# A change to a kernel

A Trainium2 kernel in raw Bass. Each change is traced through the code before it is run; then its result is given, and at the end why.

## The inputs

From the reference program:

~~~python
D_MODEL = 2048
BATCH = 1
SEQ = 256
DEPTH = 1
CHUNK = 64
EPS = 1e-6
N_MOD = 9
D_FF = 5632
SSD_D_INNER = 2048
SSD_HEAD_DIM = 64
SSD_HEADS = SSD_D_INNER // SSD_HEAD_DIM
SSD_GROUPS = 8
SSD_STATE = 128
SSD_CONV = 4
SSD_XBC = SSD_D_INNER + 2 * SSD_GROUPS * SSD_STATE
ATT_HEADS = 16
ATT_KV_HEADS = 4
ATT_HEAD_DIM = 128
ATT_WIDTH = ATT_HEADS * ATT_HEAD_DIM
ATT_KV_WIDTH = ATT_KV_HEADS * ATT_HEAD_DIM
IDX_HEADS = 16
IDX_HEAD_DIM = 64
TOPK_MAX = 256
Q_BLOCK = 128
ALIBI_MAX_BIAS = 8.0
N_BRANCH = 2
IN_SPLITS = (SSD_D_INNER, SSD_XBC, SSD_HEADS, ATT_WIDTH, ATT_KV_WIDTH, ATT_KV_WIDTH,
             IDX_HEADS * IDX_HEAD_DIM, IDX_HEAD_DIM, IDX_HEADS, N_BRANCH * D_MODEL)
D_IN_PROJ = sum(IN_SPLITS)
kernel_name = 'hybrid_ssd_dsa_macaron_block'
~~~

The reference program's inputs, by name, type and shape:

~~~text
x: float32 [1, 256, 2048]
c: float32 [1, 2048]
positions: int32 [1, 256]
w_ada: float32 [1, 2048, 18432]
b_ada: float32 [1, 18432]
norm_ffn1: float32 [1, 2048]
ffn1_w1: float32 [1, 2048, 5632]
ffn1_w3: float32 [1, 2048, 5632]
ffn1_w2: float32 [1, 5632, 2048]
norm_mix: float32 [1, 2048]
w_in: float32 [1, 2048, 14448]
ssd_conv_w: float32 [1, 4, 4096]
ssd_conv_b: float32 [1, 4096]
ssd_dt_bias: float32 [1, 32]
ssd_a_log: float32 [1, 32]
ssd_d: float32 [1, 32]
ssd_norm: float32 [1, 2048]
q_norm: float32 [1, 128]
k_norm: float32 [1, 128]
w_br_ssd: float32 [1, 2048, 2048]
w_br_att: float32 [1, 2048, 2048]
w_out: float32 [1, 2048, 2048]
norm_ffn2: float32 [1, 2048]
ffn2_w1: float32 [1, 2048, 5632]
ffn2_w3: float32 [1, 2048, 5632]
ffn2_w2: float32 [1, 5632, 2048]
~~~

## The kernel

This version passes the check below. Parts that the changes do not touch are left out, as marked.

~~~python
from contextlib import ExitStack
import numpy as np
import concourse.bass as bass
from concourse import mybir
F32 = mybir.dt.float32
F32R = mybir.dt.float32r
I32 = mybir.dt.int32
ALU = mybir.AluOpType
ACT = mybir.ActivationFunctionType
AX = mybir.AxisListType
P = 128
T = 256
HALF = T // P
D = 2048
KT = D // P
FF = 5632
NB = 512
FBLK = FF // NB
QB = D // NB
UNIT = 2 * NB
UPB = KT // 2
# ... lines 22 to 24 left out
EPS = 1e-6
CHUNK = 64
N_MOD = 9
ADA_COLS = 1024
ADA_RING = 4
# ... lines 30 to 36 stand in the diff
ADA_MIX = ADA_FIRST + ADA_PEELED + TRIPS
ADA_MIXED = 3
ADA_MERGE = ADA_MIX + ADA_MIXED
ADA_FFN2 = ADA_MERGE + QB - 1
SSD_H = 32
# ... lines 42 to 62 left out
class At:
    def __init__(self, n0, per=0, trip=0):
        self.n0, self.per, self.trip = n0, per, trip
    def __add__(self, k):
        return At(self.n0 + k, self.per, self.trip)
    def slot(self, ring):
        assert self.per % ring == 0
        return self.n0 % ring
    def count(self, each=1, plus=0):
        n = self.n0 // each + plus
        if self.per == 0:
            return n
        assert self.per % each == 0
        return self.trip * (self.per // each) + n
def build(nc, x, c, positions, w_ada, b_ada, norm_ffn1, ffn1_w1, ffn1_w3, ffn1_w2, norm_mix, w_in,
# ... lines 78 to 82 left out
    def place(name, offset, shape, dt=F32):
        return nc.alloc_sbuf_tensor_at(name, [P, *shape], dt, offset=origin + offset)
    def region(size):
        at = base[0]
        base[0] += (size + 31) // 32 * 32
        return at
    KB = 1024
# ... lines 90 to 92 left out
    xT_hi = place("xT_hi", region(KT * T * 4), [KT, T], F32R)
    xT_lo = place("xT_lo", region(KT * T * 4), [KT, T], F32R)
    xT_raw = place("xT_raw", base[0] - KT * T * 4, [KT, T])
# ... lines 96 to 99 left out
    vecT = place("vecT", region(114 * 4), [114])
    convT = place("convT", region(128 * 4), [128])
    badaT = place("badaT", region(144 * 4), [144])
    modT = place("modT", region(144 * 4), [144])
    cact = place("cact", region(KT * 4), [KT])
    ident = place("ident", region(P * 4), [P])
    upper = place("upper", region(P * 4), [P])
    ones = place("ones", region(P * 4), [P])
    scale_col = place("scale_col", region(KT * 4), [KT])
# ... lines 109 to 117 left out
    dt_bias = place("dt_bias", region(SSD_H * 4), [SSD_H])
    a_exp = place("a_exp", region(SSD_H * 4), [SSD_H])
    skip = place("skip", region(SSD_H * 4), [SSD_H])
# ... lines 121 to 143 left out
    ada_acc = [place("ada_acc0", at_temp + 16 * KB, [ADA_COLS]), place("ada_acc1", at_temp + 40 * KB, [ADA_COLS])]
# ... lines 145 to 148 left out
    norm_tmp = place("norm_tmp", at_temp + 20 * KB, [2, 2, T])
# ... lines 150 to 153 left out
    pos_row = place("pos_row", at_temp + 38 * KB, [T], I32)
    pos_col = place("pos_col", at_temp + 39 * KB, [HALF], I32)
# ... lines 156 to 192 left out
    gate_mix = place("gate_mix", at_temp + 8 * KB, [QB, NB])
    gates = (gate_ffn, gate_mix, gate_ffn)
    gate_dram = nc.dram_tensor("gate_rows", (3, KT, P), F32).ap()
    h_dram = nc.dram_tensor("h_spill", (P, HALF, D), F32).ap()
    psum = ctx.enter_context(nc.psum_tensor("psum", [P, 8, NB], F32))
    def sem(name):
        return ctx.enter_context(nc.semaphore(name))
    raw_in = [sem(f"raw_in{k}") for k in range(RAW)]
    hi_ready = sem("hi_ready")
    split_ready = sem("split_ready")
    unit_done = sem("unit_done")
# ... lines 204 to 209 stand in the diff
    c_in = sem("c_in")
    c_turned = sem("c_turned")
    c_ready = sem("c_ready")
    x_in = sem("x_in")
    consts = sem("consts")
# ... lines 215 to 219 left out
    staged = sem("staged")
# ... lines 221 to 225 left out
    scale_ready = sem("scale_ready")
    xn_turned = sem("xn_turned")
    xm_ready = sem("xm_ready")
    xhi_ready = sem("xhi_ready")
    xlo_ready = sem("xlo_ready")
# ... lines 231 to 245 left out
    pos_in = sem("pos_in")
# ... lines 247 to 263 left out
    a_exp_ready = sem("a_exp_ready")
# ... lines 265 to 312 left out
    FRONT = MIX + UPB
    FRONT_COLS = SSD_H + G0 - KI0
    FRONT_KT = KT // 2
    FRONT_UNITS = range(FRONT, FRONT + 2)
# ... lines 317 to 329 left out
    ffn_base = [0, MEND + UPB]
    Y_ADDS = [0, (FBLK + QB) * QB]
    Y_MIX = FBLK * QB
    ffn_w = [(ffn1_w1[0], ffn1_w3[0], ffn1_w2[0]), (ffn2_w1[0], ffn2_w3[0], ffn2_w2[0])]
    ffn_norm_col = [16, 48]
# ... lines 335 to 346 stand in the diff
    BODY = 2 * BLOCK
    mod_cols = lambda chunk: slice(chunk * KT, (chunk + 1) * KT)
    def rows_cols(w, row, cols):
        return w[row:row + 2 * P, cols].rearrange("(k p) n -> p k n", p=P)
    def span(start, size):
        return slice(start, start + size) if isinstance(start, int) else bass.ds(start, size)
    def ffn_sources(f, first, i):
        w1, w3, w2 = ffn_w[f]
        if first:
            cols = (slice(0, NB), slice(0, NB), slice(NB, 2 * NB))
            return [rows_cols((w1, w3, w1)[w], 2 * P * j, cols[w]) for w, j in FIRST_ORDER]
        w2_rows = w2[span(i * NB, NB), :]
        cols = span((i + 1) * NB, NB)
# ... lines 360 to 368 left out
    def block_sources(w, cols):
        return [rows_cols(w, 2 * P * u, cols) for u in range(UPB)]
    def merge_sources(b, trip):
        sl = (lambda base: slice(base, base + NB)) if b == 0 else (lambda base: bass.ds(trip * NB + (base + NB), NB))
        parts = block_sources(w_in[0], sl(G0)) + block_sources(w_in[0], sl(G0 + D))
        if b:
            parts += ffn_w2_sources(w_out[0][bass.ds(trip * NB, NB), :])
        return parts + block_sources(w_br_ssd[0], sl(0)) + block_sources(w_br_att[0], sl(0))
    def ada_source(e, k):
        return w_ada[0][k * P:(k + 1) * P, span(e * ADA_COLS, ADA_COLS)]
# ... lines 379 to 386 stand in the diff
        if m.n0 < ffn2:
            return 2 + m.n0 % 2, (m + -merge).count(each=2, plus=landed + 1), m.count(plus=-1)
# ... lines 389 to 398 stand in the diff
        return sum(1 for i in ADA_SHARE if i < m)
    def ada_own(m):
        return m - ada_shared(m)
    def ada_at(i):
        return LATE + i * 5 // 4
    def ada_unit_after(where, w):
        if where == "peeled":
            at = [ada_at(i) for i in range(ADA_PEELED * KT)]
        elif where == "trip":
            at = [6 + 2 * i for i in range(KT)]
        else:
            at = [1 + 2 * i for i in range(KT)]
        return at.index(w) if w in at else None
    def mixed_ada(n):
# ... lines 413 to 415 left out
        at = [1 + 27 * k // 16 for k in range(KT)]
        return (ADA_MIX + i, at.index(w)) if i < ADA_MIXED and w in at else None
    mixed_ada_end = [FRONT_END + 4 * UPB * i + 2 * UPB + 4 for i in range(ADA_MIXED)]
    ADA_SUM_AT = 2 * UPB + 4
# ... lines 420 to 425 left out
    def _(sp):
        def load_unit(n, source):
            s = n.slot(RAW)
            if n.n0 >= RAW:
                sp.wait_ge(split_ready, n.count(plus=1 - RAW))
            sp.dma_start(as2(raw[:, s, :]), source).then_inc(raw_in[s], 16)
        def load_ada(m, source):
            slot, _, free = ada_slot(m)
            if free is not None:
                sp.wait_ge(ada_used, free)
            sp.dma_start(ada_row(slot), source).then_inc(ada_in[slot], 16)
        def load_first(m):
            slot = m % ADA_DEEP
            old = m - ADA_DEEP
            if old in ADA_SHARE:
# ... lines 441 to 449 stand in the diff
            if m in UNIT_LOADS:
                u = UNIT_LOADS.index(m)
                load_unit(At(u), first_sources[u])
        for f in range(2):
            n = ffn_base[f]
            peeled = ffn_sources(f, True, 0) + ffn_sources(f, False, 0) + ffn_sources(f, False, 1)
            for u, source in enumerate(peeled):
                if f or u >= LATE:
                    load_unit(At(n + u), source)
                i = ada_unit_after("peeled", u)
                if i is not None:
                    e, k = divmod(i, KT)
                    e += (ADA_FIRST, ADA_FFN2)[f]
                    if f and i == 0:
                        sp.wait_ge(unit_done, n)
# ... lines 465 to 477 left out
            for n in range(MIX, M0):
                if n in FRONT_UNITS:
                    s = At(n).slot(RAW)
                    rows = slice((n - FRONT) * FRONT_KT * P, (n - FRONT + 1) * FRONT_KT * P)
                    dst = raw[:, s, 0:FRONT_KT * FRONT_COLS].rearrange("p (k n) -> p k n", k=FRONT_KT)
                    sp.wait_ge(split_ready, n + 1 - RAW)
                    sp.dma_start(dst[:, :, 0:SSD_H],
                                 w_in[0][rows, DT0:DT0 + SSD_H].rearrange("(k p) n -> p k n", p=P)).then_inc(front_in[n - FRONT], 16)
                    sp.dma_start(dst[:, :, SSD_H:],
                                 w_in[0][rows, KI0:G0].rearrange("(k p) n -> p k n", p=P)).then_inc(raw_in[s], 16)
# ... lines 488 to 494 left out
            sp.wait_ge(logits_ready, HEADS)
# ... lines 496 to 503 left out
        for q in range(QB):
            cols = slice(q * NB, (q + 1) * NB)
            sp.wait_ge(h_ready, 2 * QB + q + 1)
            sp.dma_start(out[0].rearrange("(s p) d -> p s d", p=P)[:, :, cols], h[:, :, cols]).then_inc(stored, 16)
        sp.wait_ge(stored, 16 * QB)
    @block.gpsimd
    def _(pool):
        nc.gpsimd.memset(ident[:], 0.0).then_inc(consts, 1)
        nc.gpsimd.memset(upper[:], 1.0).then_inc(consts, 1)
        nc.gpsimd.memset(ones[:], 1.0).then_inc(consts, 1)
# ... lines 514 to 520 left out
        def inverse_root(dst, mid, src, size, signal):
            nc.gpsimd.tensor_scalar(mid, src, 1.0 / size, EPS, ALU.mult, ALU.add).then_inc(mean_ready, 1)
            means[0] += 1
            pool.wait_ge(mean_ready, means[0])
            nc.gpsimd.tensor_tensor(dst, mid, mhalf[:, 0:src.shape[-1]], ALU.pow).then_inc(signal, 1)
        def norm(f):
# ... lines 527 to 531 left out
            rows = rstd_row[:].rearrange("p (o t) -> p o t", o=1).broadcast_to((P, 2, T))
            for j in range(UPB):
                pool.wait_ge(staged, UPB * f + j + 1)
                if j >= 2:
                    pool.wait_ge(xlo_ready, UPB * f + j - 1)
                nc.gpsimd.tensor_tensor(norm_tmp[:, j % 2], xT_raw[:, 2 * j:2 * j + 2, :], rows, ALU.mult).then_inc(xm_ready, 1)
        def gate(k):
# ... lines 539 to 541 left out
            pool.dma_start(gates[k][:].rearrange("p q (r n) -> p (q r) n", n=P),
                           gate_dram[k:k + 1].broadcast_to((P, KT, P))).then_inc(gate_ready, 16)
# ... lines 544 to 565 left out
    def _(act):
        done = [0]
        def rows(dst, src):
            act.dma_start(dst, src).then_inc(rows_in, 16)
        act.dma_start(c_row[0:KT, :], c[0].rearrange("(r n) -> r n", n=P)).then_inc(c_in, 16)
        act.wait_ge(c_ready, 1)
        nc.scalar.activation(cact[:], vecT[:, 0:KT], ACT.Silu).then_inc(cact_ready, 1)
        row = 0
        for v, count in ((c, 16), (norm_ffn1, 16), (norm_mix, 16), (norm_ffn2, 16), (ssd_norm, 16),
                         (ssd_conv_b, 32), (q_norm, 1), (k_norm, 1)):
            rows(vecs[row:row + count, :], v[0].rearrange("(r n) -> r n", n=P))
            row += count
# ... lines 578 to 591 stand in the diff
                done[0] += 1
        def cast(n):
            act.wait_ge(raw_in[n.slot(RAW)], n.count(each=RAW, plus=1) * 16)
            if n.n0 >= SPLIT:
                act.wait_ge(unit_done, n.count(plus=1 - SPLIT))
            size = UNIT
            if n.per == 0 and n.n0 in FRONT_UNITS:
# ... lines 599 to 606 stand in the diff
                ins = nc.scalar.activation(y[:, half, cols], h[:, half, cols], ACT.Square,
                                           accum_out=ssum[:, half, q:q + 1])
            ins.then_inc(squares, 1)
        def stage(f, j):
            act.wait_ge(xn_turned, UPB * f + j + 1)
            bank = turn_bank(f, j)
            if f == 0:
                ins = nc.scalar.activation(xT_raw[:, 2 * j:2 * j + 2, :], psum[:, bank, :].rearrange("p (k t) -> p k t", k=2), ACT.Copy)
            else:
                for k in range(2):
                    ins = nc.scalar.activation(xT_raw[:, 2 * j + k, :], psum[:, bank, k * T:(k + 1) * T], ACT.Copy,
                                               scale=scale_col[:, 2 * j + k:2 * j + k + 1])
            ins.then_inc(staged, 1)
        def norm_first():
            act.wait_ge(x_in, 16)
# ... lines 622 to 624 left out
            for half in range(HALF):
                nc.scalar.activation(y[:, half, :], h[:, half, :], ACT.Copy, scale=rstd[:, half:half + 1]).then_inc(xn_ready, 1)
# ... lines 627 to 629 left out
        def turn_tail(f, n):
            for q in range(QB):
# ... lines 632 to 636 left out
                if q == 0:
                    act.wait_ge(scale_ready, SETS + f)
                stage(f, 2 * q)
                cast_units(n + 2 * q + 6)
                stage(f, 2 * q + 1)
        def gate_copy(k):
# ... lines 643 to 653 stand in the diff
                else:
                    for k in range(2):
                        col = mod_cols((0, 3, 6)[f]).start + 2 * j + k
                        ins = nc.scalar.activation(xT_hi[:, 2 * j + k, :], norm_tmp[:, j % 2, k, :], ACT.Identity,
                                                   bias=modT[:, col:col + 1])
                ins.then_inc(xhi_ready, 1)
                if f:
# ... lines 661 to 666 stand in the diff
                ins = nc.scalar.activation(silu_a[:, s, :], psum[:, bank + s, :], ACT.Silu)
            ins.then_inc(silu_ready, 1)
        def act_hi(o, bank=4):
            act.wait_ge(act_turned, o.count(plus=1))
            for j in range(2):
# ... lines 672 to 712 left out
        def conv_in(b):
# ... lines 714 to 721 left out
            for j in range(2):
                src = psum[:, pair(b) + j, :].rearrange("p (k t) -> p k t", k=2)
                nc.scalar.activation(padded[:, b % 2, 2 * j:2 * j + 2, 3:3 + T], src, ACT.Copy)
            channel = {"xs": 0, "b": 16, "c": 24}[kind[b]] + 4 * WBLOCKS[b][1]
            for k in range(4):
                ins = nc.scalar.activation(conv[:, k, :], psum[:, pair(b) + k // 2, (k % 2) * T:(k % 2 + 1) * T],
                                           ACT.Identity, scale=convT[:, 96 + channel + k:97 + channel + k],
                                           bias=vecT[:, 80 + channel + k:81 + channel + k])
            ins.then_inc(pair_read[b % 2], 1)
        def conv_silu(b):
            act.wait_ge(taps, 12 * (b + 1))
            i = WBLOCKS[b][1]
            dst = {"xs": conv, "b": bT, "c": cT}[kind[b]]
            first = 0 if kind[b] == "xs" else 4 * i
            nc.scalar.activation(dst[:, first:first + 4, :], conv[:], ACT.Silu).then_inc(conv_out, 1)
# ... lines 737 to 753 left out
        def front_out():
# ... lines 755 to 761 left out
            nc.scalar.activation(sp_e[:], sp_e[:], ACT.Exp, scale=-1.0).then_inc(dt_exp, 1)
# ... lines 763 to 792 left out
        def q_out(i, j):
            act.wait_ge(head_turned, 1 + 2 * i + j + 1)
            act.wait_ge(q_scale_ready, 1)
            nc.scalar.activation(qT[:, 2 * j:2 * j + 2, :], psum[:, 7, :].rearrange("p (k t) -> p k t", k=2),
                                 ACT.Copy, scale=q_scale[:, 0:1]).then_inc(head_ready, 1)
# ... lines 798 to 804 left out
        def decay_exp(g):
            act.wait_ge(seg_ready, g + 1)
            nc.scalar.activation(decay[:], decay[:], ACT.Exp).then_inc(decay_ready, 1)
# ... lines 808 to 812 left out
        def y_hi_out(g):
            act.wait_ge(y_turned, g + 1)
            for k in range(2):
                ins = nc.scalar.activation(yT_hi[:, 2 * g + k, :], psum[:, 4, k * T:(k + 1) * T], ACT.Copy,
                                           scale=vecT[:, 64 + 2 * g + k:65 + 2 * g + k])
            ins.then_inc(y_hi, 1)
        def probs_exp(a):
            act.wait_ge(logits_ready, a + 1)
            for half in range(HALF):
                ins = nc.scalar.activation(probs[:, a % 2, half, :], probs[:, a % 2, half, :], ACT.Exp,
                                           bias=row_max[:, a % 2, half:half + 1],
# ... lines 824 to 834 left out
        def gate_out(n, b, which):
# ... lines 836 to 838 left out
            dst = (sg0, sg1)[which]
# ... lines 840 to 842 left out
        def merged_hi(b):
            act.wait_ge(merged_turned, b.count(plus=1))
# ... lines 845 to 927 left out
    def _(dve):
        done = [0]
        def sub(n):
            dve.wait_ge(hi_ready, n.count(plus=1))
            size = FRONT_KT * FRONT_COLS if n.per == 0 and n.n0 in FRONT_UNITS else UNIT
            nc.vector.tensor_tensor(w_lo[:, n.slot(SPLIT), 0:size], raw[:, n.slot(RAW), 0:size],
                                    w_hi[:, n.slot(SPLIT), 0:size], ALU.subtract).then_inc(split_ready, 1)
        def sub_units(upto):
            while done[0] < upto:
                sub(At(done[0]))
                done[0] += 1
        def ada_acc_of(e):
            if e.per == 0 and (e.n0 < ADA_FIRST + ADA_PEELED or e.n0 >= ADA_FFN2):
                return ada_acc[e.n0 % 2], True
            return ada_acc[0], False
        def ada_add(m, k):
            slot, landed, _ = ada_slot(m)
            e = At(m.n0 // KT, m.per // KT, m.trip)
            acc, two = ada_acc_of(e)
            dve.wait_ge(ada_in[slot], landed * 16)
# ... lines 948 to 954 stand in the diff
                nc.vector.scalar_tensor_tensor(out=acc[:], in0=src, scalar=cact[:, k:k + 1], in1=acc[:],
                                               op0=ALU.mult, op1=ALU.add).then_inc(ada_used, 1)
        def mod_out(e, bank, sets=1):
# ... lines 958 to 969 stand in the diff
            dve.wait_ge(rows_turned, 1)
            nc.vector.tensor_copy(vecT[:, KT:114], psum[:, 0, KT:114])
            nc.vector.tensor_copy(convT[:], psum[:, 0, 128:256])
            nc.vector.tensor_copy(badaT[:], psum[:, 0, 256:400]).then_inc(cols_ready, 1)
        def position_rows():
            dve.wait_ge(pos_in, 16 * 5)
            dve.wait_ge(cols_ready, 1)
            nc.vector.tensor_scalar(q_scale[:], vecT[:, 112:113], float(HD ** -0.5), None, ALU.mult).then_inc(q_scale_ready, 1)
            nc.vector.tensor_copy(key_pos[:], pos_row[:])
            nc.vector.tensor_copy(query_pos[:], pos_col[:]).then_inc(pos_ready, 1)
            dve.wait_ge(pos_ready, 1)
            nc.vector.tensor_scalar(pos_row[:], pos_row[:], 6, None, ALU.arith_shift_right)
            nc.vector.tensor_scalar(pos_col[:], pos_col[:], 6, None, ALU.arith_shift_right).then_inc(pos_ready, 1)
            dve.wait_ge(pos_ready, 2)
            nc.vector.tensor_copy(key_chunk[:], pos_row[:])
            nc.vector.tensor_copy(query_chunk[:], pos_col[:]).then_inc(pos_ready, 1)
        def sum_squares(f):
            dve.wait_ge(squares, QB * (f + 1))
# ... lines 988 to 1005 stand in the diff
                e, k = divmod(peeled[f], KT)
                e += (ADA_FIRST, ADA_FFN2)[f]
                ada_add(At(e * KT + k), k)
                peeled[f] += 1
        mixed = [MIX]
        def ada_mixed():
            while mixed[0] < done[0]:
                if mixed_ada(mixed[0]):
# ... lines 1014 to 1023 stand in the diff
            dve.wait_ge(xhi_ready, UPB * f + j + 1)
            if f == 0:
                ins = nc.vector.tensor_tensor(xT_lo[:, 2 * j:2 * j + 2, :], norm_tmp[:, j % 2], xT_hi[:, 2 * j:2 * j + 2, :],
                                              ALU.subtract)
            else:
                for k in range(2):
                    col = 2 * j + k
                    ins = nc.vector.scalar_tensor_tensor(out=xT_lo[:, col, :], in0=norm_tmp[:, j % 2, k, :],
# ... lines 1032 to 1072 stand in the diff
            sub_units(first + 2)
            for j in range(UPB):
                if j:
                    lo(f, j - 1)
                    sub_units(first + j + 2)
                    ada_mixed() if f == 1 else ada_peeled(1)
            lo(f, UPB - 1)
        def prod(o, n, bank=2):
            dve.wait_ge(unit_done, n.count())
            dve.wait_ge(silu_ready, o.count(plus=1))
# ... lines 1083 to 1087 left out
        def act_lo(o, bank=4):
            dve.wait_ge(ahi_ready, o.count(plus=1))
# ... lines 1090 to 1162 left out
        def finish(n, adds, k, factor):
            for q in range(QB):
                sub_units(n.n0 + min(2 * q + 4, UPB))
                cols = slice(q * NB, (q + 1) * NB)
# ... lines 1167 to 1189 left out
                nc.vector.tensor_tensor(h[:, :, cols], h[:, :, cols], y[:, :, cols], ALU.add).then_inc(h_ready, 1)
        def pair(b):
            return 2 * (b % 2)
        def conv_tap(b, j):
# ... lines 1194 to 1197 left out
            for k in range(4):
                if j:
                    dve.wait_ge(taps, 12 * b + 4 * (j - 1) + k + 1)
                col = 32 * j + channel + k
                nc.vector.scalar_tensor_tensor(out=conv[:, k, :], in0=padded[:, b % 2, k, j:j + T],
                                               scalar=convT[:, col:col + 1], in1=conv[:, k, :],
                                               op0=ALU.mult, op1=ALU.add).then_inc(taps, 1)
# ... lines 1205 to 1214 left out
        def dt_rest(part):
# ... lines 1216 to 1232 left out
            dve.wait_ge(a_exp_ready, 1)
# ... lines 1234 to 1236 left out
        def cum_out():
# ... lines 1238 to 1240 left out
            nc.vector.tensor_tensor(acum[:, 2, :], psum[:, 4, 64:96], acum[:, 0, :], ALU.add).then_inc(acum_ready, 1)
# ... lines 1242 to 1265 left out
        def ssd_gate(g):
# ... lines 1267 to 1275 left out
            nc.vector.tensor_tensor(yg2[:], psum[:, 7, :].rearrange("p (s n) -> p s n", s=2), yg[:], ALU.add).then_inc(y_step, 1)
# ... lines 1277 to 1290 left out
        def head_sum(i):
            dve.wait_ge(sq_ready, i + 1)
            nc.vector.tensor_reduce(h_sum[:], sq[:].rearrange("p s (k d) -> p (s k) d", d=HD), AX.X, ALU.add).then_inc(head_sums, 1)
# ... lines 1294 to 1343 left out
        def top_out():
# ... lines 1345 to 1348 left out
            nc.vector.tensor_tensor(dist[:], dist[:], score[:], ALU.add).then_inc(dist_ready, 1)
        def logits_out(a):
# ... lines 1351 to 1356 left out
            nc.vector.scalar_tensor_tensor(out=probs[:, a % 2], in0=dist[:], scalar=-slope,
                                           in1=psum[:, 5, :].rearrange("p (s t) -> p s t", s=2),
                                           op0=ALU.mult, op1=ALU.add).then_inc(logit_step, 1)
# ... lines 1360 to 1371 left out
        def merge_ssd(n, b):
            dve.wait_ge(unit_done, n.count())
            dve.wait_ge(pair_read[0], (b + NW // 2 + 1).count() if not b.per else At(NW // 2 + 1 + 2 * b.n0, 2, b.trip).count())
# ... lines 1375 to 1377 left out
        def merge_att(n, b):
            dve.wait_ge(unit_done, n.count())
            dve.wait_ge(pair_read[1], (b + NW // 2 + 1).count() if not b.per else At(NW // 2 + 1 + 2 * b.n0, 2, b.trip).count())
# ... lines 1381 to 1383 left out
            dve.wait_ge(pair_read[1], At(NW // 2 + 2 + 2 * b.n0, 2 if b.per else 0, b.trip).count())
            dve.wait_ge(pair_read[0], At(NW // 2 + 2 + 2 * b.n0, 2 if b.per else 0, b.trip).count())
            nc.vector.tensor_tensor(sg0[:], sg0[:], sg1[:], ALU.add).then_inc(merged, 1)
        def merged_lo(b):
            dve.wait_ge(m_hi, b.count(plus=1))
# ... lines 1389 to 1477 left out
    def _(pe):
        def turn(dst, src, rows_=P):
            return nc.tensor.transpose(dst, src, ident[0:rows_, 0:rows_])
        def unit(n, hi, lo, kt, bank, first, last):
            pe.wait_ge(split_ready, n.count(plus=1))
# ... lines 1483 to 1493 left out
        def sum_ada(bank, acc=ada_acc[0], at=0):
            for j in range(8):
                ins = nc.tensor.matmul(psum[:, bank, at + j:at + j + 1], acc[:, j * P:(j + 1) * P], ones[:, 0:1],
                                       start=True, stop=True)
            ins.then_inc(ada_summed, 1)
        def turn_act(o, bank=4):
            pe.wait_ge(prod_ready, o.count(plus=1))
            for k in range(4):
                for half in range(HALF):
# ... lines 1503 to 1529 stand in the diff
        turn(psum[:, 0, 256:384], badas[:, 0, :])
        turn(psum[:, 0, 384:400], badas[0:16, 1, :], 16).then_inc(rows_turned, 1)
        def turn_x(f, j, src):
            bank = turn_bank(f, j)
            for k in range(2):
                for half in range(HALF):
                    ins = turn(psum[:, bank, k * T + half * P:k * T + (half + 1) * P],
# ... lines 1537 to 1559 stand in the diff
                pe.wait_ge(staged, UPB * f + j - 1)
            turn_x(f, j, h)
        def turn_tail(f, u):
            if u >= 4:
                turn_h(f, u - 4)
            if u == UPB:
                for j in range(5, UPB):
                    turn_h(f, j)
                pe.wait_ge(rstd_ready, f + 1)
                for half in range(HALF):
                    ins = nc.tensor.matmul(psum[:, 4, half * P:(half + 1) * P], rstd[:, half:half + 1].broadcast_to((P, P)),
                                           ident[:], start=True, stop=True)
                ins.then_inc(row_ready, 1)
# ... lines 1573 to 1587 stand in the diff
            def second(n, o, adds):
                for u in range(UPB):
                    if u == 5:
                        turn_act(o, 0)
                    unit(n + u, xT_hi, xT_lo, 2 * u, 4, u == 0, u == UPB - 1)
                for q in range(QB):
                    if q == 0:
                        pe.wait_ge(alo_ready, o.count(plus=1))
                    if q == 2:
                        pe.wait_ge(y_added, (adds + 1).count())
                        pe.wait_ge(silu_ready, o.count(plus=2))
                    if q == 3:
                        pe.wait_ge(prod_ready, o.count(plus=2))
                    for k in range(2):
                        unit(n + (UPB + 2 * q + k), aT_hi, aT_lo, 2 * k, SECOND_BANKS[q], k == 0, k == 1)
            def hidden(n, o, adds, mods=None, ada=None, after_second=False):
                pe.wait_ge(silu_ready, o.count(plus=1))
# ... lines 1605 to 1612 left out
                for q in range(QB):
                    bank = 6 if q % 2 == 0 else 4
                    if q == 0:
                        pe.wait_ge(alo_ready, o.count(plus=1))
                        pe.wait_ge(mod_ready, mods.count())
# ... lines 1618 to 1620 left out
                        unit(n + (UPB + 2 * q + k), aT_hi, aT_lo, 2 * k, bank, k == 0, k == 1)
                for u in range(UPB):
                    if 2 * UPB + u == ADA_SUM_AT:
                        pe.wait_ge(y_added, (adds + QB).count())
# ... lines 1625 to 1634 stand in the diff
            hidden(At(n0 + FIRST + SECOND), At(o0 + 1), At(Y_ADDS[f] + QB), At(ada0), At(ada0), after_second=True)
            with pe.Fori(0, TRIPS) as trip:
                piece = At(ada0 + ADA_PEELED, 1 if f == 0 else 0, trip)
                for e in range(2):
                    hidden(At(n0 + PEELED + e * BLOCK, BODY, trip), At(o0 + 2 + e, 2, trip),
# ... lines 1640 to 1642 left out
            pe.wait_ge(mod_ready, (ADA_MIX, N_ADA)[f])
# ... lines 1644 to 1656 left out
        def fm_unit(n, kt, bank, first, last):
            pe.wait_ge(split_ready, n + 1)
            s = n % SPLIT
            for j in range(4):
                o = psum[:, bank + j // 2, (j % 2) * T:(j % 2 + 1) * T]
                for k in range(2):
                    cols = slice(k * NB + j * P, k * NB + (j + 1) * P)
# ... lines 1664 to 1679 left out
        def turn_gate(chunk):
            turn(psum[0:KT, 0, 0:P], modT[:, mod_cols(chunk)]).then_inc(gate_turned, 1)
        def plain(o, a, b, first=True, last=True):
# ... lines 1683 to 1692 left out
        def cumulate():
# ... lines 1694 to 1697 left out
            plain(psum[:, 4, 64:96], ones[:], dta[:, 0, :]).then_inc(cum_ready, 1)
# ... lines 1699 to 1716 left out
        def ssd_y(g):
# ... lines 1718 to 1720 left out
            if g == 2:
                pe.wait_ge(mod_ready, ADA_MERGE)
# ... lines 1723 to 1735 left out
        def index(j):
# ... lines 1737 to 1744 left out
            for half in range(HALF):
                for e in range(2):
                    rows = slice(64 * e, 64 * e + 64)
# ... lines 1748 to 1790 left out
        def turn_merged(b, adds=None):
            pe.wait_ge(merged, b.count(plus=1))
# ... lines 1793 to 1811 left out
        def mixer():
            for n in range(MIX, M0):
                if n in mixed_ada_end:
                    i = mixed_ada_end.index(n)
                    pe.wait_ge(ada_used, (ADA_MIX + i + 1) * KT)
# ... lines 1817 to 1847 left out
                if b == 0:
                    if u == 0:
                        pe.wait_ge(staged, UPB * 2)
                    pe.wait_ge(xlo_ready, UPB + u + 1)
# ... lines 1852 to 1855 left out
            for n in range(M0, M1):
# ... lines 1857 to 1860 left out
                part, u = divmod(n - M0, UPB)
                merge_unit(At(n), part, u, At(NW // 2 + part // 2))
            with pe.Fori(0, QB - 1) as trip:
                m = At(M1, MBODY, trip)
                for part in range(5):
                    for u in range(UPB):
                        if part * UPB + u == MBODY - 4:
                            pe.wait_ge(ada_used, At((ADA_MERGE + 1) * KT, KT, trip).count())
# ... lines 1869 to 1889 left out
        def merge_unit(n, part, u, reads):
# ... lines 1891 to 1896 left out
            hi, lo = ((xT_hi, xT_lo), (xT_hi, xT_lo), (yT_hi, yT_lo), (oT_hi, oT_lo))[part]
# ... lines 1898 to 1937 left out
~~~

## The check

Each version is built for the chip and then run in the instruction-level simulator with its race detector on. The run must end, and the outputs must be finite and agree with the reference within bounds. A version can fail by a data race, a semaphore race, a deadlock, NaN or inf, wrong values, a read of memory that it has not written, or a refusal by the build. The simulator fills memory that was never written with NaN and refuses most reads of bytes that still belong to an earlier tile.

## Change 1, to the kernel above

~~~diff
--- before.py
+++ after.py
@@ -30,7 +30,7 @@
 ADA_DEEP = 8
 N_ADA = N_MOD * D // ADA_COLS
 ADA_FIRST = 4
-ADA_SHARE = (1, 6, 11, 17, 22, 27, 33, 38, 43, 49, 54, 60)
+ADA_SHARE = (1, 6, 11, 22, 38)
 N_SHARE = len(ADA_SHARE)
 ADA_PEELED = 2
 TRIPS = (FBLK - 3) // 2
@@ -204,6 +204,8 @@
     ada_in = [sem(f"ada_in{k}") for k in range(ADA_DEEP)]
     ada_used = sem("ada_used")
     ada_taken = sem("ada_taken")
+    part_summed = sem("part_summed")
+    part_ready = sem("part_ready")
     ada_summed = sem("ada_summed")
     mod_ready = sem("mod_ready")
     rows_in = sem("rows_in")
@@ -335,12 +337,17 @@
     FIRST = 3 * UPB
     FIRST_ORDER = [(w, j) for j in range(UPB) for w in range(3)]
     FIRST_BANK = (0, 2, 6)
-    UNIT_LOADS = (13, 15, 16, 17, 25, 26, 27, 28, 34, 35, 37, 39, 44, 46, 48, 49, 53, 55, 60, 62)
-    UNIT_SPLITS = (None, 18, 19, 20, 26, 27, 29, 31, 36, 38, 40, 41, 45, 47, 52, 54, 56, 57, 61, 63)
+    UNIT_LOADS = (13, 15, 16, 17, 25, 26, 27, 28, 34, 35, 37, 39, 44, 46, 48, 49, 53, 55, 59, 60)
+    UNIT_SPLITS = (17, 18, 19, 20, 26, 27, 29, 31, 36, 38, 40, 41, 45, 47, 51, 52, 54, 56, 60, 61)
     W1_DONE = FIRST - 2
-    SETS = QB
-    PER_SET = FIRST // SETS
+    SET_TILES = ((0, 4), (4, 4), (8, 4), (12, 2), (14, 2))
+    SET_START = (0, 16, 32, 48, 56, 64)
+    SETS = len(SET_TILES)
+    PIECES = SET_START[-1]
+    SET_ORDER = [e for e, (tile, count) in enumerate(SET_TILES) for _ in range(count // 2)]
     LATE = 20
+    def set_of(m):
+        return max(e for e in range(SETS) if SET_START[e] <= m)
     BLOCK = 3 * UPB
     SECOND = 2 * UPB
     PEELED = FIRST + SECOND + BLOCK
@@ -379,8 +386,8 @@
     def ada_slot(m):
         first, merge, ffn2 = ADA_FIRST * KT, ADA_MERGE * KT, ADA_FFN2 * KT
         if m.n0 < first:
-            return m.n0 % ADA_DEEP, m.n0 // ADA_DEEP + 1, None
-        deep = (first + ADA_DEEP - 1) // ADA_DEEP
+            return m.n0 % ADA_DEEP, landed_first(m.n0), None
+        deep = landed_first(PIECES - 1)
         if m.n0 < merge:
             return m.n0 % ADA_RING, (m + -first).count(each=ADA_RING, plus=deep + 1), m.count(plus=1 - ADA_RING)
         landed = deep + (merge - first) // ADA_RING
@@ -389,10 +396,15 @@
         slot = m.n0 % ADA_RING
         before = landed + ((ffn2 - merge) // 2 if slot >= 2 else 0)
         return slot, (m + -ffn2).count(each=ADA_RING, plus=before + 1), max(m.n0 + 1 - ADA_RING, ffn2)
-    def first_source(m):
-        q, k = divmod(m, KT)
-        both = w_ada[0][k * P:(k + 1) * P, 0:2 * D].rearrange("p (c n) -> p c n", c=2)
-        return both[:, :, q * NB:(q + 1) * NB]
+    def first_sources_of(m):
+        e = set_of(m)
+        tile, count = SET_TILES[e]
+        each = 4 // count
+        k = (m - SET_START[e]) * each
+        rows = [w_ada[0][(k + r) * P:(k + r + 1) * P, 0:2 * D].rearrange("p (c n) -> p c n", c=2) for r in range(each)]
+        return [row[:, :, tile * P:(tile + count) * P] for row in rows]
+    def landed_first(m):
+        return sum(4 // SET_TILES[set_of(i)][1] for i in range(m % ADA_DEEP, m + 1, ADA_DEEP))
     def ada_row(slot):
         return ada_raw[:, slot, :] if slot < ADA_RING else ada_more[:, slot - ADA_RING, :]
     def ada_shared(m):
@@ -441,9 +453,13 @@
                 sp.wait_ge(ada_taken, ada_shared(old + 1))
             elif old >= 0:
                 sp.wait_ge(ada_used, ada_own(old + 1))
-            sp.dma_start(ada_row(slot).rearrange("p (c n) -> p c n", c=2), first_source(m)).then_inc(ada_in[slot], 16)
+            sources = first_sources_of(m)
+            for r, source in enumerate(sources):
+                size = ADA_COLS // len(sources)
+                dst = ada_row(slot)[:, r * size:(r + 1) * size].rearrange("p (c n) -> p c n", c=2)
+                sp.dma_start(dst, source).then_inc(ada_in[slot], 16)
         first_sources = ffn_sources(0, True, 0)
-        for m in range(SETS * KT):
+        for m in range(PIECES):
             load_first(m)
             if m == 1:
                 sp.dma_start(h[:], x[0].rearrange("(s p) d -> p s d", p=P)).then_inc(x_in, 16)
@@ -578,14 +594,6 @@
         rows(convs[:], ssd_conv_w[0].rearrange("j (r n) -> (j r) n", n=P))
         rows(badas[:, 0, :], b_ada[0][0:P * P].rearrange("(r n) -> r n", n=P))
         rows(badas[0:16, 1, :], b_ada[0][P * P:].rearrange("(r n) -> r n", n=P))
-        def spread(dst, src):
-            act.dma_start(dst, src.rearrange("(o n) -> o n", o=1).broadcast_to((P, src.shape[0]))).then_inc(pos_in, 16)
-        spread(dt_bias[:], ssd_dt_bias[0])
-        spread(a_exp[:], ssd_a_log[0])
-        spread(skip[:], ssd_d[0])
-        spread(pos_row[:], positions[0])
-        act.dma_start(pos_col[:], positions[0].rearrange("(s p) -> p s", p=P),
-                      allow_slow_non_contiguous=True).then_inc(pos_in, 16)
         def cast_units(upto):
             while done[0] < upto:
                 cast(At(done[0]))
@@ -599,8 +607,18 @@
                 act.wait_ge(front_in[n.n0 - FRONT], 16)
                 size = FRONT_KT * FRONT_COLS
             nc.scalar.activation(w_hi[:, n.slot(SPLIT), 0:size], raw[:, n.slot(RAW), 0:size], ACT.Copy).then_inc(hi_ready, 1)
-        act.wait_ge(pos_in, 16 * 5)
-        nc.scalar.activation(a_exp[:], a_exp[:], ACT.Exp).then_inc(a_exp_ready, 1)
+        def small_loads():
+            def spread(dst, src):
+                act.dma_start(dst, src.rearrange("(o n) -> o n", o=1).broadcast_to((P, src.shape[0]))).then_inc(pos_in, 16)
+            spread(dt_bias[:], ssd_dt_bias[0])
+            spread(a_exp[:], ssd_a_log[0])
+            spread(skip[:], ssd_d[0])
+            spread(pos_row[:], positions[0])
+            act.dma_start(pos_col[:], positions[0].rearrange("(s p) -> p s", p=P),
+                          allow_slow_non_contiguous=True).then_inc(pos_in, 16)
+        def a_exp_out():
+            act.wait_ge(pos_in, 16 * 5)
+            nc.scalar.activation(a_exp[:], a_exp[:], ACT.Exp).then_inc(a_exp_ready, 1)
         def square(f, q):
             cols = slice(q * NB, (q + 1) * NB)
             for half in range(HALF):
@@ -643,11 +661,20 @@
             act.wait_ge(gate_turned, k + 1)
             nc.scalar.activation(gate_rows[0:KT, :], psum[0:KT, 0, 0:P], ACT.Copy).then_inc(gate_copied, 1)
         def norm(f):
-            FIRST_CASTS = {1: 8, 3: 14, 5: LATE}
+            FIRST_CASTS = {1: 8, 3: 14, 5: 18, 6: LATE}
             if f:
                 act.wait_ge(row_ready, f)
                 nc.scalar.activation(rstd_row[:], psum[:, 4, 0:T], ACT.Copy).then_inc(row_copied, 1)
             for j in range(UPB):
+                if f == 0:
+                    act.wait_ge(scale_ready, SET_ORDER[j] + 1)
+                    if j >= 2:
+                        act.wait_ge(xlo_ready, j - 1)
+                    for k in range(2):
+                        col = 2 * j + k
+                        ins = nc.scalar.activation(norm_tmp[:, j % 2, k, :], xT_raw[:, col, :], ACT.Identity,
+                                                   scale=scale_col[:, col:col + 1], bias=modT[:, col:col + 1])
+                    ins.then_inc(xm_ready, 1)
                 act.wait_ge(xm_ready, UPB * f + j + 1)
                 if f == 0:
                     ins = nc.scalar.activation(xT_hi[:, 2 * j:2 * j + 2, :], norm_tmp[:, j % 2], ACT.Copy)
@@ -661,6 +688,10 @@
                     cast_units((0, MIX, ffn_base[1])[f] + j + 2)
                 elif j in FIRST_CASTS:
                     cast_units(FIRST_CASTS[j])
+                    if j == 1:
+                        small_loads()
+                    if j == 3:
+                        a_exp_out()
         def silu(o, bank=0):
             act.wait_ge(prod_ready, o.count()) if o.n0 else None
             for s in range(HALF):
@@ -948,7 +979,7 @@
             src = ada_row(slot)
             if k == 0:
                 if e.n0 >= (2 if two else 1):
-                    dve.wait_ge(ada_summed, e.count(plus=-1 if two else 0))
+                    dve.wait_ge(ada_summed, e.count(plus=-1 if two and e.n0 > ADA_FIRST else 0))
                 nc.vector.tensor_scalar(acc[:], src, cact[:, 0:1], None, ALU.mult).then_inc(ada_used, 1)
             else:
                 dve.wait_ge(ada_used, m.count())
@@ -958,12 +989,26 @@
             cols = span(e.count() * 8, 8 * sets)
             dve.wait_ge(ada_summed, e.count(plus=sets))
             nc.vector.tensor_tensor(modT[:, cols], psum[:, bank, 0:8 * sets], badaT[:, cols], ALU.add).then_inc(mod_ready, sets)
+        def set_summed(e):
+            if e == SETS - 2:
+                dve.wait_ge(part_summed, 1)
+            else:
+                dve.wait_ge(ada_summed, min(e, SETS - 2) + 1)
         def mod_first(e):
-            def quarter(t):
-                return t[:, 0:2 * KT].rearrange("p (c k) -> p c k", c=2)[:, :, 4 * e:4 * e + 4]
-            dve.wait_ge(ada_summed, e + 1)
-            nc.vector.tensor_tensor(quarter(modT), psum[:, 4 + e % 2, 0:8].rearrange("p (c k) -> p c k", c=2),
-                                    quarter(badaT), ALU.add).then_inc(mod_ready, 1)
+            tile, count = SET_TILES[e]
+            def both(t):
+                return t[:, 0:2 * KT].rearrange("p (c k) -> p c k", c=2)[:, :, tile:tile + count]
+            set_summed(e)
+            ready = part_ready if e == SETS - 2 else mod_ready
+            nc.vector.tensor_tensor(both(modT), psum[:, 4 + e % 2, 0:2 * count].rearrange("p (c k) -> p c k", c=2),
+                                    both(badaT), ALU.add).then_inc(ready, 1)
+            if e == SETS - 2:
+                dve.wait_ge(part_ready, 1)
+            else:
+                dve.wait_ge(mod_ready, min(e, SETS - 2) + 1)
+            part = slice(tile, tile + count)
+            nc.vector.scalar_tensor_tensor(out=scale_col[:, part], in0=modT[:, mod_cols(1)][:, part], scalar=1.0,
+                                           in1=vecT[:, KT:2 * KT][:, part], op0=ALU.add, op1=ALU.mult).then_inc(scale_ready, 1)
         dve.wait_ge(c_turned, 1)
         nc.vector.tensor_copy(vecT[:, 0:KT], psum[:, 1, 0:KT]).then_inc(c_ready, 1)
         def columns():
@@ -988,18 +1033,25 @@
             nc.vector.tensor_reduce(row_sums[:], ssum[:], AX.X, ALU.add).then_inc(sums_ready, 1)
         dve.wait_ge(cact_ready, 1)
         def ada_first(m):
-            e, k = divmod(m, KT)
-            acc, slot = ada_acc[e % 2], m % ADA_DEEP
-            dve.wait_ge(ada_in[slot], (m // ADA_DEEP + 1) * 16)
+            e = set_of(m)
+            each = 4 // SET_TILES[e][1]
+            k = (m - SET_START[e]) * each
+            acc, row = ada_acc[e % 2], ada_row(m % ADA_DEEP)
+            dve.wait_ge(ada_in[m % ADA_DEEP], landed_first(m) * 16)
             if k == 0:
                 if e >= 2:
                     dve.wait_ge(ada_summed, e - 1)
-                ins = nc.vector.tensor_scalar(acc[:], ada_row(slot), cact[:, 0:1], None, ALU.mult)
             else:
                 dve.wait_ge(ada_used, ada_own(m))
-                ins = nc.vector.scalar_tensor_tensor(out=acc[:], in0=ada_row(slot), scalar=cact[:, k:k + 1], in1=acc[:],
-                                                     op0=ALU.mult, op1=ALU.add)
-            ins.then_inc(ada_used, 1 + N_SHARE if m == SETS * KT - 1 else 1)
+            size = ADA_COLS // each
+            for r in range(each):
+                cols = slice(r * size, (r + 1) * size)
+                if k == 0:
+                    ins = nc.vector.tensor_scalar(acc[:, cols], row[:, cols], cact[:, r:r + 1], None, ALU.mult)
+                else:
+                    ins = nc.vector.scalar_tensor_tensor(out=acc[:, cols], in0=row[:, cols], scalar=cact[:, k + r:k + r + 1],
+                                                         in1=acc[:, cols], op0=ALU.mult, op1=ALU.add)
+            ins.then_inc(ada_used, 1 + N_SHARE if m == PIECES - 1 else 1)
         peeled = [0, 0]
         def ada_peeled(f):
             while peeled[f] < ADA_PEELED * KT and done[0] > ffn_base[f] + ada_at(peeled[f]):
@@ -1014,10 +1066,10 @@
                     e, k = mixed_ada(mixed[0])
                     ada_add(At(e * KT + k), k)
                 mixed[0] += 1
-        def scale_out(f, mods, part=slice(0, KT)):
+        def scale_out(f, mods):
             dve.wait_ge(mod_ready, mods)
-            nc.vector.scalar_tensor_tensor(out=scale_col[:, part], in0=modT[:, mod_cols((1, 4, 7)[f])][:, part], scalar=1.0,
-                                           in1=vecT[:, 16 * (f + 1):16 * (f + 1) + KT][:, part], op0=ALU.add,
+            nc.vector.scalar_tensor_tensor(out=scale_col[:], in0=modT[:, mod_cols((1, 4, 7)[f])], scalar=1.0,
+                                           in1=vecT[:, 16 * (f + 1):16 * (f + 1) + KT], op0=ALU.add,
                                            op1=ALU.mult).then_inc(scale_ready, 1)
         def lo(f, j):
             shift = mod_cols((0, 3, 6)[f]).start
@@ -1032,41 +1084,26 @@
                                                          scalar=modT[:, shift + col:shift + col + 1], in1=xT_hi[:, col, :],
                                                          op0=ALU.add, op1=ALU.subtract)
             ins.then_inc(xlo_ready, 1)
-        def norm_set(e):
-            mod_first(e)
-            scale_out(0, e + 1, slice(4 * e, 4 * e + 4))
-            dve.wait_ge(scale_ready, e + 1)
-            for j in (2 * e, 2 * e + 1):
-                dve.wait_ge(staged, j + 1)
-                if j >= 2:
-                    dve.wait_ge(xlo_ready, j - 1)
-                for k in range(2):
-                    col = 2 * j + k
-                    ins = nc.vector.tensor_scalar(norm_tmp[:, j % 2, k, :], xT_raw[:, col, :], scale_col[:, col:col + 1],
-                                                  modT[:, col:col + 1], ALU.mult, ALU.add)
-                ins.then_inc(xm_ready, 1)
         def norm_first():
-            for m in range(SETS * KT):
-                e, k = divmod(m, KT)
+            turned = [j for j in range(UPB)]
+            for m in range(PIECES):
+                e, at = set_of(m), m - SET_START[set_of(m)]
                 if m not in ADA_SHARE:
                     ada_first(m)
                 if m == 8:
                     columns()
                 if m == 9:
                     sum_squares(0)
-                if m == 12:
+                if m == 44:
                     position_rows()
-                if e and k == 1:
-                    norm_set(e - 1)
-                    if e == 1:
-                        sub_units(1)
-                    lo(0, 2 * e - 2)
-                    lo(0, 2 * e - 1)
+                if e and at == 1:
+                    mod_first(e - 1)
                 if m in UNIT_SPLITS:
                     sub_units(UNIT_SPLITS.index(m) + 1)
-            norm_set(SETS - 1)
-            lo(0, UPB - 2)
-            lo(0, UPB - 1)
+                if e and at >= 2 and turned and SET_ORDER[turned[0]] < e:
+                    lo(0, turned.pop(0))
+            mod_first(SETS - 1)
+            lo(0, turned.pop(0))
         def norm(f):
             first = (0, MIX, ffn_base[1])[f]
             sum_squares(f)
@@ -1503,27 +1540,35 @@
                     ins = turn(psum[:, bank + k // 2, (k % 2) * T + half * P:(k % 2) * T + (half + 1) * P],
                                act_tok[:, half, k * P:(k + 1) * P])
             ins.then_inc(act_turned, 1)
-        def share(i):
-            m = ADA_SHARE[i]
-            e, k = divmod(m, KT)
-            first = m == min(a for a in ADA_SHARE if a // KT == e)
-            if first and e >= 2:
-                pe.wait_ge(mod_ready, e - 1)
+        def set_free(e):
+            if e >= 2:
+                pe.wait_ge(mod_ready, min(e - 1, SETS - 2))
+        def share(m):
+            e = set_of(m)
+            i = m - SET_START[e]
+            first = m == min(a for a in ADA_SHARE if set_of(a) == e)
+            if first:
+                set_free(e)
             slot = m % ADA_DEEP
             pe.wait_ge(cact_ready, 1)
-            pe.wait_ge(ada_in[slot], (m // ADA_DEEP + 1) * 16)
+            pe.wait_ge(ada_in[slot], landed_first(m) * 16)
             for j in range(8):
-                ins = nc.tensor.matmul(psum[:, 4 + e % 2, j:j + 1], ada_row(slot)[:, j * P:(j + 1) * P], cact[:, k:k + 1],
+                ins = nc.tensor.matmul(psum[:, 4 + e % 2, j:j + 1], ada_row(slot)[:, j * P:(j + 1) * P], cact[:, i:i + 1],
                                        start=first and j == 0, stop=False, skip_group_check=True)
             ins.then_inc(ada_taken, 1)
-        def share_set(e, part):
-            mine = [i for i, m in enumerate(ADA_SHARE) if m // KT == e]
-            for i in mine[part:part + 1]:
-                share(i)
+        def keep_warm(e, m, count):
+            pe.wait_ge(ada_in[m % ADA_DEEP], landed_first(m) * 16)
+            for _ in range(count):
+                nc.tensor.matmul(psum[:, 4 + (e + 1) % 2, :], xT_hi[:, 0, 0:P], xT_hi[:, 0:2, :].rearrange("p k t -> p (k t)"),
+                                 start=True, stop=True)
+        def warm_up(count):
+            pe.wait_ge(x_in, 16)
+            for _ in range(count):
+                nc.tensor.matmul(psum[:, 5, :], ident[:], h[:, 0, 0:NB], start=True, stop=True)
         pe.wait_ge(consts, 6)
         pe.wait_ge(c_in, 16)
         turn(psum[:, 1, 0:KT], c_row[0:KT, :], KT).then_inc(c_turned, 1)
-        share_set(0, 0)
+        share(ADA_SHARE[0])
         pe.wait_ge(rows_in, 16 * 11)
         turn(psum[:, 0, 0:114], vecs[0:114, :], 114)
         turn(psum[:, 0, 128:256], convs[:])
@@ -1537,23 +1582,27 @@
                                src[:, half, (2 * j + k) * P:(2 * j + k + 1) * P])
             ins.then_inc(xn_turned, 1)
         def sum_first(e):
-            last = (e + 1) * KT
+            last = SET_START[e + 1]
+            count = SET_TILES[e][1]
             pe.wait_ge(ada_used, last if e == SETS - 1 else ada_own(last))
-            opened = any(m // KT == e for m in ADA_SHARE)
-            if not opened and e >= 2:
-                pe.wait_ge(mod_ready, e - 1)
+            opened = any(set_of(m) == e for m in ADA_SHARE)
+            if not opened:
+                set_free(e)
             for j in range(8):
-                ins = nc.tensor.matmul(psum[:, 4 + e % 2, j:j + 1], ada_acc[e % 2][:, j * P:(j + 1) * P], ones[:, 0:1],
-                                       start=not opened and j == 0, stop=True, skip_group_check=True)
-            ins.then_inc(ada_summed, 1)
-        share_set(0, 1)
-        share_set(0, 2)
+                at = j % (2 * count)
+                ins = nc.tensor.matmul(psum[:, 4 + e % 2, at:at + 1], ada_acc[e % 2][:, j * P:(j + 1) * P], ones[:, 0:1],
+                                       start=not opened and j == 0, stop=j >= 8 - 2 * count, skip_group_check=True)
+            ins.then_inc(part_summed if e == SETS - 2 else ada_summed, 1)
+        share(ADA_SHARE[1])
+        share(ADA_SHARE[2])
+        warm_up(2)
         pe.wait_ge(xn_ready, 2)
         for j in range(UPB):
             if j >= 2:
                 pe.wait_ge(staged, j - 1)
             turn_x(0, j, y)
         sum_first(0)
+        warm_up(3)
         def turn_h(f, j):
             pe.wait_ge(h_ready, (f - 1) * QB + j // 2 + 1)
             if j >= 2:
@@ -1573,15 +1622,18 @@
         def ffn(f):
             n0 = ffn_base[f]
             o0 = f * FBLK
+            SHARE_AT = {2: ADA_SHARE[3], 8: ADA_SHARE[4]}
+            SUM_AT = {4: (1, range(27, 32)), 10: (2, range(43, 48)), 14: (3, ()), 19: (4, ())}
             for u, (w, j) in enumerate(FIRST_ORDER):
                 if u == 0:
                     pe.wait_ge(staged, UPB * (2 * f + 1))
-                e, i = divmod(u, PER_SET)
-                if f == 0 and e + 1 < SETS:
-                    if i % 2 == 0:
-                        share_set(e + 1, i // 2)
-                    if i == PER_SET - 2:
-                        sum_first(e + 1)
+                if f == 0 and u in SHARE_AT:
+                    share(SHARE_AT[u])
+                if f == 0 and u in SUM_AT:
+                    e, pieces = SUM_AT[u]
+                    for m in pieces:
+                        keep_warm(e, m, 4)
+                    sum_first(e)
                 if w == 0:
                     pe.wait_ge(xlo_ready, UPB * 2 * f + j + 1)
                 unit(At(n0 + u), xT_hi, xT_lo, 2 * j, FIRST_BANK[w], j == 0, j == UPB - 1)
@@ -1625,10 +1677,10 @@
                         if ada and ada.per:
                             pe.wait_ge(ada_used, At((ada.n0 + 1) * KT, KT, ada.trip).count())
                             sum_ada(6)
-                        elif ada:
-                            for i in range(ADA_PEELED):
-                                pe.wait_ge(ada_used, (ada.n0 + i + 1) * KT)
-                                sum_ada(6, ada_acc[(ada.n0 + i) % 2], 8 * i)
+                    if ada and ada.per == 0 and 2 * UPB + u in (ADA_SUM_AT, ADA_SUM_AT + 2):
+                        i = (2 * UPB + u - ADA_SUM_AT) // 2
+                        pe.wait_ge(ada_used, (ada.n0 + i + 1) * KT)
+                        sum_ada(6, ada_acc[(ada.n0 + i) % 2], 8 * i)
                     unit(n + (2 * UPB + u), xT_hi, xT_lo, 2 * u, 2, u == 0, u == UPB - 1)
             ada0 = (ADA_FIRST, ADA_FFN2)[f]
             second(At(n0 + FIRST), At(o0), At(Y_ADDS[f]))
~~~

### Trace

1. The hunks in order.
   - `ADA_SHARE` shrinks to (1, 6, 11, 22, 38).
   - New semaphores `part_summed` and `part_ready`.
   - `SET_TILES`, `SET_START`, `SETS = 5`, `PIECES = 64`, `SET_ORDER`, `set_of`, and new load and split points.
   - `ada_slot`, `first_sources_of`, `landed_first`: `ada_in` counts, two DMAs per piece in sets 3 and 4.
   - ScalarE: `small_loads` and `a_exp_out` move into `norm(0)`, and the scale-and-shift into `norm_tmp` moves there from VectorE.
   - VectorE: the `ada_add` wait, `mod_first` (which now also writes `scale_col`), `ada_first`, `scale_out`, `norm_first`; `norm_set` is removed and `position_rows` goes from m=12 to m=44.
   - TensorE: `set_free`, `share`, `keep_warm` and `warm_up` (banks 4 and 5), `sum_first`, `SHARE_AT`, `SUM_AT`, and the peeled sums in bank 6 separated.

2. Counts of `ada_used`. There are 64 pieces, 5 of them shared. VectorE does 59, and the last adds `1 + N_SHARE` = 6, giving 58 + 6 = 64 = `ADA_FIRST * KT`. `sum_first(0)` waits for own(16) = 13, set 1 for 28, set 2 for 43, set 3 for 51, set 4 for 64. All are reachable. The first piece of the later ring, m=64, waits for 61, which only the final jump meets.

3. Counts of `ada_in`. Slot 0 holds pieces 0, 8, ..., 40 (six DMAs), then 48 and 56 with two each: 10. Slot 7 gives 6 + 2 + 2 = 10 as well, so `deep = landed_first(PIECES - 1)` suits every ring slot. Can a wait pass with one half landed? The Trainium skill's DMA page says only the full count shows that data landed. Piece 48 waits for 8 * 16, which needs both of its DMAs, and the DMAs of piece 56 start only after `ada_used` covers 48. No other increment can fill the count.

4. Layout of sets 3 and 4. Each half row has 512 values: in set 3, c0 tiles 12 and 13, c1 tiles 12 and 13; in set 4, tiles 14 and 15 of each. `ada_first` puts even rows in `acc[:, 0:512]` and odd rows in 512:1024; at k=0 both use `tensor_scalar` with `cact[:, r:r + 1]`, so nothing unwritten is read. `sum_first` has `at = j % 4`: j=0 starts and clears the bank's bits, j=1..3 overwrite clear columns, j=4..7 add. By the PSUM page that is the right sum. For four tiles, `at = j`. `mod_first` reads `0:2 * count` as (c k), the same order.

5. Set semaphores. `ada_summed` and `mod_ready` get 1, 2, 3 from sets 0 to 2 and 4 from set 4; set 3 has its own pair. `scale_ready` reaches 5, and `SETS + f` = 6 for f=1 follows one `scale_out`. Accumulators: set 2 waits for `ada_summed` 1, set 3 for 2, set 4 for 3. Then `ada_add` for e=4 waits for 4 (`acc0` last used by set 4). For e=5 it waits for 4, and set 3's sum precedes set 4's on TensorE. The changed `plus` is therefore right.

6. Moving `position_rows` removes its early `wait_ge(cols_ready, 1)`. Does `mod_first(0)` at m=17 read `badaT` and `vecT` unordered after `columns()` at m=8? `ada_first(9)` is issued after those copies, and `ada_first(10)` waits for own(10) = 8, which includes piece 9's completion. VectorE is strict FIFO, so the copies are covered.

7. ScalarE reads `xT_raw`, which it wrote itself in `stage`, and the old wait on `staged` went with `norm_set`. For j=0, 1, `scale_ready` 1 comes from `sum_first(0)`, issued after turn 7 waited for `staged` 6. For j=6, 7 the needed `scale_ready` values 4 and 5 follow unit 0's wait for `staged` 8. Every read is covered. `xT_lo` aliases `xT_raw`; `lo(0, j)` waits for `xhi_ready` j+1, after ScalarE's read. `norm_tmp[j % 2]` is rewritten only after `xlo_ready` j-1. The operands (SBUF, `[P, 1]` scale and bias) are legal.

8. PSUM banks. `keep_warm(1, ...)` at u=4 writes bank 4, which `mod_first(0)` reads. Unit 0 waited for `xlo_ready` 1, which descends from `scale_ready` 1, so that read is over. `keep_warm(2, ...)` at u=10 writes bank 5, read by `mod_first(1)`. Unit 6 waited for `xlo_ready` 3, hence `scale_ready` 2. Set 1's open group in bank 5 is not touched by the bank 4 matmuls, nor set 2's group by those in bank 5. `xT_hi[:, 0:2]` was written for j=0.
   `warm_up` uses bank 5, `ident` (after `consts`) and `h` (after `x_in`), before share 22 opens bank 5. `turn_bank` is left out, so its banks for f=0 cannot be compared with bank 5.

9. Deadlock, early part. At m=17 VectorE runs `mod_first(0)`, then split 1, which needs cast 0; ScalarE makes cast 0 at the end of its `norm_first`, before j=0, so it needs no `scale_ready`. `lo` 0 and 1 run at m=18 and 19. TensorE takes share 22 at u=2, before piece 30 needs its slot. The sum at u=4 needs piece 31; the split at m=29 is of unit 6, needing `unit_done` 7 - `SPLIT`. `SPLIT` is left out; 3 or more suffices, and these points were the same before. Share 38 at u=8 needs units through 7 (split 8 at m=31, `xlo_ready` 3 from m=34), ahead of piece 46.

10. Deadlock, late part. At u=10 piece 47 is needed; split 13 at m=45 needs `unit_done` 13 - `SPLIT`, again fine at 3. At m=49 `mod_first(2)`; `lo(0, 4)` at m=50; the split at m=51 needs cast 14, made after j=5, which needs `xlo_ready` 4. That is satisfied. The split at m=56 comes after piece 55, which frees u=14. At m=57 `mod_first(3)`, at m=58 `lo(0, 6)`, whose j=6 needs `scale_ready` 4 and `xlo_ready` 5. Cast 19, split at m=61, needs `unit_done` 20 - `SPLIT`, at most 17, while TensorE reaches u=19 with `xlo_ready` 7. Then the sum of set 4, `mod_first(4)` and `lo(0, 7)` finish. No cycle appears.

11. Position and A loads. `small_loads` is issued after cast 7; the read at m=44 waits for `pos_in` 80, and ScalarE gets there without needing m=44. `a_exp` is still guarded by `a_exp_ready`. The peeled sums use columns 0:8 at u=4 and 8:16 at u=6 of bank 6; the second start clears bits, not data, and `mod_out` waits for `plus=sets`.

12. Weighing. No printed line gives a fault. The riskiest new access is the warm matmul writing banks 4 and 5; `wait_ge(xlo_ready, ...)` before units 0 and 6 closes it for `keep_warm`, while for `warm_up` the unseen `turn_bank` leaves some doubt. The forecast is a pass, with a race on bank 5 the main alternative.

Verdict before the run: it passes the check (chance of passing: 84 in 100).

### Result

The version passed the check. It also gave the right result on a Trainium2 chip.

## Why change 1 passed

A near version deadlocked:

~~~text
DeadlockException: Deadlock detected!
simulate(): machine quiescent with 30 timeline(s) still parked — deadlock:
  core 0 I-2474: parked on SemWait { wait: SyncWait { sync_type: semaphore, id: 151, ant_name: Some("gate_copied"), wait_mode: sem_ge_imm, wait_value: Some(1), wait_reg: None }, receive_overhead_ns: 8 }
  core 0 I-2728: parked on SemWait { wait: SyncWait { sync_type: semaphore, id: 138, ant_name: Some("scale_ready"), wait_mode: sem_ge_imm, wait_value: Some(4), wait_reg: None }, receive_overhead_ns: 4 }
[cut]
~~~

From that version to this one:

~~~diff
--- before.py
+++ after.py
@@ -662,5 +662,5 @@
             nc.scalar.activation(gate_rows[0:KT, :], psum[0:KT, 0, 0:P], ACT.Copy).then_inc(gate_copied, 1)
         def norm(f):
-            FIRST_CASTS = {1: 8, 3: 14, 5: 17, 6: LATE}
+            FIRST_CASTS = {1: 8, 3: 14, 5: 18, 6: LATE}
             if f:
                 act.wait_ge(row_ready, f)
~~~

The tightest place is set 3's hand-over between VectorE and ScalarE. `UNIT_SPLITS` has 56 at index 17, so at m=56 VectorE runs `sub_units(18)`, whose last split, of unit 17, waits for `hi_ready` 18. Only at m=57 does it run `mod_first(3)`, which raises `scale_ready` to 4.

ScalarE's j=6 waits for `SET_ORDER[6] + 1` = 4. Cast 17 must therefore be issued before that wait. `FIRST_CASTS = {1: 8, 3: 14, 5: 18, 6: LATE}` does this: after j=5 ScalarE makes casts 14 to 17, giving `hi_ready` 18.

The near version had `5: 17`. Its casts stopped at unit 16, and cast 17 stood behind the j=6 wait, while VectorE stood at m=56 for that cast. The message shows I-2728 parked on `scale_ready` with `wait_value: Some(4)`, which only the j=6 wait asks for in the printed code. VectorE's wait on `hi_ready` is likely among the cut lines. The `gate_copied` wait is likely a consequence.

The rule comes from the code: each engine's stream is in order, so a producer placed behind a wait that depends on its own result never runs.

The trace in hindsight. The forecast was right. Step 10 decided it, but it left out the one link that the near version breaks. For m=56 it says only that the split "comes after piece 55, which frees u=14"; it never asks whether cast 17 precedes the j=6 wait for `scale_ready` 4. It checked the cast for m=51 and the one for m=61, not this one. Step 12 then named the warm matmuls as the main risk.

Steps 9 and 10 rested on the unseen `SPLIT`, step 8 on the unseen `turn_bank`. The pass settles both doubts for the simulator; the correct chip result shows only that no harm appeared in that run.

To carry over. When one engine's casts are batched at fixed points and another splits them at fixed pieces, check for every split that its cast stands before any wait on a signal that the splitting engine raises only afterwards, the last item of each batch included.
